# A change to a kernel

A Trainium2 kernel in raw Bass. Each change is traced through the code before it is run; then its result is given, and at the end why.

## The inputs

From the reference program:

~~~python
D_MODEL = 1024
BATCH = 1
SEQ = 256
DEPTH = 2
CHUNK = 64
Q_BLOCK = 128
MEM_LEN = 256
A_HEADS = 8
A_HEAD_DIM = 64
A_LEFT_CHUNKS = 8
A_BAND = (A_LEFT_CHUNKS + 1) * CHUNK
A_REL_MIN = -(CHUNK - 1)
A_REL_MAX = 256
A_REL_SIZE = A_REL_MAX - A_REL_MIN + 1
B_HEADS = 8
B_Q_LORA = 384
B_KV_LORA = 256
B_NOPE = 64
B_ROPE = 32
B_V = 64
ROPE_BASE = 10000.0
C_HEADS = 8
C_HEAD_DIM = 64
N_BRANCHES = 3
BRANCH_WIDTH = 512
A_COLS = 3 * A_HEADS * A_HEAD_DIM
B_COLS = B_Q_LORA + B_KV_LORA + B_ROPE
C_COLS = 3 * C_HEADS * C_HEAD_DIM
GATE_COLS = N_BRANCHES * D_MODEL
IN_COLS = A_COLS + B_COLS + C_COLS + C_HEADS + GATE_COLS
XA_HEADS = 4
XA_HEAD_DIM = 128
FFN_HIDDEN = ((8 * D_MODEL // 3 + 255) // 256) * 256
LN_EPS = 1e-5
RMS_EPS = 1e-6
CTX_LEN = 256
GRID_W = 64
A_WIDTH = 512
A_GROUPS = 4
CHUNK_2 = 128
B_QK_DIM = 64
B_V_DIM = 2 * B_QK_DIM
B_WIDTH = B_HEADS * B_V_DIM
QK_COLS = 2 * B_HEADS * B_QK_DIM
ROPE_THETA = 10000.0
C_WIDTH = 512
CONV_W = 3
N_BRANCH = 3
A_U = 0
def setup_inputs(seed=0):
    out = dict(first_inputs(seed))
    for name, value in second_inputs(seed + 1).items():
        if name != "x":
            out[name + "_2"] = value
    return out
def setup_inputs(seed=0):
    import zlib
    import numpy as np
    out = dict(_drawn_inputs(seed))
    spreads = {}
    factors = {'b_gate': 8.0,
     'b_q_norm': 8.0,
     'b_kv_norm': 8.0,
     'norm1_g_2': 4.497,
     'norm2_g_2': 18.791,
     'sgu_ln_g_2': 49.944,
     'sgu_b_2': 49.648,
     'q_norm_g_2': 29.551,
     'k_norm_g_2': 34.774,
     'lam_q1_2': 3.299,
     'lam_k1_2': 200.0,
     'lam_q2_2': 6.346,
     'lam_k2_2': 200.0,
     'subln_g_2': 200.0,
     'ffn_conv_b_2': 20.447}
    for name, (base, spread) in spreads.items():
        noise = np.random.default_rng([zlib.crc32(name.encode()), seed]).standard_normal(out[name].shape)
        drawn = base * np.exp(spread * noise) if base else spread * noise
        out[name] = __import__('jax').numpy.asarray(drawn.astype(out[name].dtype))
    for name, factor in factors.items():
        out[name] = (out[name] * factor).astype(out[name].dtype)
    return out
~~~

## The kernel

This version passes the check below. Parts that the changes do not touch are left out, as marked.

~~~python
from collections import Counter
from contextlib import ExitStack, contextmanager
import concourse.bass as bass
from concourse import mybir
F32, F32R, I32, BF16 = mybir.dt.float32, mybir.dt.float32r, mybir.dt.int32, mybir.dt.bfloat16
ALU, ACT, AX = mybir.AluOpType, mybir.ActivationFunctionType, mybir.AxisListType
P, D, T, L = 128, 1024, 256, 2
KD = D // P
CH = 512
SLOTS, UNIT = 4, 1024
FFN = 2816
NCH = FFN // 256
# ... lines 13 to 17 left out
QL, KVL, NH = 384, 256, 8
# ... lines 19 to 21 left out
P2 = dict(norm1=0, norm2=8, sgu_g=16, q_g=20, k_g=21, sub_g=22, conv=23, ffn_conv=35, ada_b=211)
NP2 = 259
# ... lines 24 to 38 left out
    def next(self, sem, n=1, view=""):
        self.seen[(sem.name, view)] += n
        return self.value((sem.name, view))
    def ahead(self, sem, n=1, view=""):
        value = self.next(sem, n, view)
        self.seen[(sem.name, view)] -= n
        return value
    def skip(self, sem, n=1, view=""):
        self.seen[(sem.name, view)] += n
    @contextmanager
    def loop(self, count):
        me = (self.name, self.n)
        self.n += 1
        before = Counter(self.seen)
        with self.eng.Fori(0, count) as i:
            self.loops.append((i, self.strides.get(me, {})))
            yield i
            self.loops.pop()
        per = {k: v - before[k] for k, v in self.seen.items() if v != before[k]}
        self.found[me] = per
        for k, v in per.items():
            self.seen[k] = before[k] + v * count
def at(start, n):
    return slice(start, start + n) if isinstance(start, int) else bass.ds(start, n)
def build(nc, a, strides):
    found = {}
    with ExitStack() as ctx:
        def sb(name, words, dt=F32, parts=P):
            return ctx.enter_context(nc.sbuf_tensor(name, [parts, words], dt))
        x = sb("x", KD * T)
        in_hi, in_lo = sb("in_hi", KD * T, F32R), sb("in_lo", KD * T, F32R)
        Z = sb("Z", 72 * T)
        br_hi, br_lo = sb("br_hi", 16 * T, F32R), sb("br_lo", 16 * T, F32R)
        raw = [sb(f"raw{i}", UNIT) for i in range(SLOTS)]
# ... lines 73 to 75 left out
        probs = sb("probs", 4 * CH)
        ytok = sb("ytok", 2 * T)
        c1, c2 = sb("c1", NC1), sb("c2", NC2 + 4)
        cosE, sinE = sb("cosE", T), sb("sinE", T)
        par1_all, par1 = sb("par1_all", L * NP1), sb("par1", NP1)
        par2_all, par2 = sb("par2_all", L * NP2), sb("par2", NP2)
        mods_all, mod = sb("mods_all", L * 48 * 2), sb("mod", 48)
        mscale = sb("mscale", 16)
        silc = sb("silc", 16)
        small = sb("small", 256)
# ... lines 86 to 90 left out
        lin = ctx.enter_context(nc.psum_tensor("lin", [P, 2, 2 * CH], F32))
        aux = ctx.enter_context(nc.psum_tensor("aux", [P, 4, CH], F32))
        def sem(name):
            return ctx.enter_context(nc.semaphore(name))
        raw_free = sem("raw_free")
        hi_ready = sem("hi_ready")
        lo_ready = sem("lo_ready")
        units_used = sem("units_used")
        x_ready = sem("x_ready")
        x_hi = sem("x_hi")
        inputs_ready = sem("inputs_ready")
# ... lines 102 to 109 left out
        proj_ready = sem("proj_ready")
# ... lines 111 to 158 left out
        yb_norm = sem("yb_norm")
        yb_trans = sem("yb_trans")
        yb_hi = sem("yb_hi")
# ... lines 162 to 167 stand in the diff
        c_landed = sem("c_landed")
        pos_landed = sem("pos_landed")
        zconst_landed = sem("zconst_landed")
        rope_ang = sem("rope_ang")
        rope_sin = sem("rope_sin")
        setup_done = sem("setup_done")
        landed = [ctx.enter_context(nc.semaphore(f"landed{i}")) for i in range(SLOTS)]
        lin_free = [ctx.enter_context(nc.semaphore(f"lin_free{i}")) for i in range(2)]
        def zt(i, n=1):
            return Z[:, i * T:(i + n) * T]
# ... lines 178 to 188 left out
        def chunk_units(unit, view, k, kn, kper, c, width=CH):
            for j in range(0, kn, kper):
                unit(view[:, at(k + j, kper), at(c, width)])
# ... lines 192 to 194 left out
        def ffn_units(unit, loop, gu, down, l):
# ... lines 196 to 204 left out
                down_pair(2 * i)
                gate_up(2 * i + 2)
                down_pair(2 * i + 1)
# ... lines 208 to 214 stand in the diff
            chunk_units(unit, w_in1, k, KD, 2, B_COL)
            chunk_units(unit, w_in1, k, KD, 4, B_COL + CH, 160)
            for j in range(3):
                chunk_units(unit, w_in1, k, KD, 2, C_COL + j * CH)
            chunk_units(unit, w_in1, k, KD, 4, F_COL, NH)
            for j in range(4):
# ... lines 221 to 226 stand in the diff
                    chunk_units(unit, w_in1, k, KD, 2, d * CH + (GATE_COL + n * D))
                    chunk_units(unit, wbr, l * 12 + n * 4, 4, 1, d * CH)
            wide_units(unit, kview(a["w_mix_out"]), k, KD)
            for j in range(2):
                chunk_units(unit, kview(a["xa_w_kv"]), k, KD, 2, j * CH)
            chunk_units(unit, kview(a["xa_w_q"]), k, KD, 2, 0)
            wide_units(unit, kview(a["xa_w_o"]), l * 4, 4)
            ffn_units(unit, loop, gu1, kview(a["ffn_w_down"]), l)
        def second_units(unit, loop, l):
# ... lines 236 to 242 left out
            with loop(2) as d:
                for n, (k0, kn, kper) in enumerate(br):
                    chunk_units(unit, w_in2, k, KD, 2, d * CH + (GATE2_COL + n * D))
                    chunk_units(unit, mix, l * 24 + k0, kn, kper, d * CH)
            wide_units(unit, mix, l * 24, KD)
            ffn_units(unit, loop, gu2, kview(a["ffn_down_2"]), l)
# ... lines 249 to 270 stand in the diff
            def load(src):
                slot = n[0] % SLOTS
                n[0] += 1
                dst = raw[slot][:, 0:src.free_size()].rearrange("p (k c) -> p k c", k=src.shape[1])
                sp.dma_start(dst, src).then_inc(landed[slot], 16)
            ada = kview(a["ada_w_2"])
            def load_ada(src):
# ... lines 278 to 303 stand in the diff
                n[0] += 1
# ... lines 305 to 311 stand in the diff
            n = [0]
            ident, ones = c1[:, 0:128], c1[:, 128:256]
            def tile(buf, i, n=1):
                return buf[:, i * T:(i + n) * T]
# ... lines 316 to 321 stand in the diff
                pe.matmul(out, wh, xh, start=start, stop=False, skip_group_check=True)
                pe.matmul(out, wh, xl, start=False, stop=False, skip_group_check=True)
                return pe.matmul(out, wl, xh, start=False, stop=stop, skip_group_check=True)
            def feature_chunk(p, kn, kper, base=0, src=None, width=CH, tiles=((0, P), (P, P), (2 * P, P), (3 * P, P))):
                xh, xl = src or (in_hi, in_lo)
                pe.wait_ge(lin_free[p], t.next(lin_free[p]))
                for k0 in range(0, kn, kper):
# ... lines 329 to 334 left out
                    mm.then_inc(units_used, 1)
# ... lines 336 to 339 left out
            def token_chunk(p, src=None):
                xh, xl = src or (in_hi, in_lo)
                pe.wait_ge(lin_free[p], t.next(lin_free[p]))
# ... lines 343 to 366 left out
            def ffn():
# ... lines 368 to 370 left out
                def down(hp):
                    pe.wait_ge(hid_lo, t.next(hid_lo))
                    for k in range(2):
# ... lines 374 to 378 left out
                        mm.then_inc(units_used, 1)
# ... lines 380 to 386 left out
                for k in range(2):
                    for half in range(2):
# ... lines 389 to 393 left out
                        mm.then_inc(units_used, 1)
            def merge(bases, kns, ready, n):
                with t.loop(2):
                    for br in range(3):
                        feature_chunk(0, KD, 2)
# ... lines 399 to 405 stand in the diff
                        pe.wait_ge(bias_landed, t.ahead(bias_landed, 32))
                        pe.wait_ge(rope_done, t.ahead(rope_done))
                        pe.wait_ge(ftok_read, t.ahead(ftok_read))
                    pe.wait_ge(staged, t.next(staged))
                    for s in range(2):
                        for tt in range(2):
                            out = aux[:, s, tt * T:(tt + 1) * T]
                            mm = pe.matmul(out, q_st[0:rows, s * T + tt * P:s * T + (tt + 1) * P],
                                           k_st[0:rows, s * 2 * T:s * 2 * T + T], start=True, stop=not rel)
                            if rel:
                                mm = pe.matmul(out, c1[:, C1["flip"]:C1["flip"] + P],
# ... lines 417 to 422 stand in the diff
                        pe.wait_ge(exp_done, t.next(exp_done))
                        for tt in range(2):
                            for kt in range(2):
# ... lines 426 to 431 stand in the diff
                    values(pair, 1, vbase, dv)
                    pe.wait_ge(y_tok_ready, t.next(y_tok_ready))
                    w = 2 * dv // P
# ... lines 435 to 448 left out
            def first_layer():
                pe.wait_ge(inputs_ready, t.next(inputs_ready))
# ... lines 451 to 502 left out
                pe.wait_ge(lin_free[0], t.next(lin_free[0]))
                pe.wait_ge(lin_free[1], t.next(lin_free[1]))
# ... lines 505 to 523 left out
                head_pairs(4, 64, 8, 64, True)
                t.skip(bias_landed, 32)
                t.skip(rope_done)
                t.skip(ftok_read)
                head_pairs(4, 96, 34, 64)
                head_pairs(4, 64, 46, 64)
                merge((0, 4, 8), (4, 4, 4), y_lo_done, 1)
                pe.wait_ge(inputs_ready, t.next(inputs_ready))
                wide(KD, (in_hi, in_lo))
                pe.wait_ge(inputs_ready, t.next(inputs_ready))
                feature_chunk(1, KD, 2, 0, (br_hi, br_lo))
                feature_mean(aux[:, 3, 0:T], x, resid_ready, mean_ready)
                token_chunk(0, (br_hi, br_lo))
# ... lines 537 to 543 stand in the diff
                feature_mean(aux[:, 3, T:2 * T], zt(32, 8), sq_ready, var_ready)
                pe.wait_ge(inputs_ready, t.next(inputs_ready))
                ffn()
                feature_mean(lin[:, 0, 0:T], x, resid_ready, mean_ready)
                feature_mean(lin[:, 0, T:2 * T], zt(32, 8), sq_ready, var_ready)
            def qk_norm_tiles(rotate):
                with t.loop(4):
                    pe.wait_ge(qk_sq, t.next(qk_sq))
                    pe.matmul(aux[:, 2, :], c2[:, C2["blk"]:C2["blk"] + P], probs[:, 0:CH],
                              start=True, stop=True).then_inc(qk_ss, 1)
                    if rotate:
                        pe.wait_ge(qk_norm, t.next(qk_norm))
                        pe.matmul(aux[:, 3, :], c2[:, C2["perm"]:C2["perm"] + P], probs[:, CH:2 * CH],
                                  start=True, stop=True).then_inc(qk_swap, 1)
# ... lines 558 to 578 left out
            def second_layer(kts, rotate):
# ... lines 580 to 591 left out
                pe.wait_ge(lin_free[1], t.next(lin_free[1]))
# ... lines 593 to 602 left out
                pe.wait_ge(lin_free[0], t.next(lin_free[0]))
                pe.wait_ge(lin_free[1], t.next(lin_free[1]))
# ... lines 605 to 611 left out
                pe.wait_ge(inputs_ready, t.next(inputs_ready))
                wide(KD, (in_hi, in_lo))
                feature_mean(aux[:, 3, 0:T], zt(0, 8), sq_ready, var_ready)
                pe.wait_ge(inputs_ready, t.next(inputs_ready))
# ... lines 616 to 637 stand in the diff
            feature_chunk(0, KD, 2)
            feature_chunk(1, KD, 2)
# ... lines 640 to 649 stand in the diff
        def _(act):
            t = Count(act, "act", strides, found)
            n = [0]
            def hi_parts(count):
                for _ in range(count):
                    slot = n[0] % SLOTS
                    n[0] += 1
                    act.wait_ge(landed[slot], t.next(landed[slot], 16))
                    act.wait_ge(units_used, t.next(units_used))
                    act.activation(whi[slot][:, :], raw[slot][:, :], ACT.Copy).then_inc(hi_ready, 1)
            def chunk_done(units):
                hi_parts(units)
                act.wait_ge(units_used, t.next(units_used, units, "done"))
# ... lines 663 to 665 left out
            def evacuate(p, units, dst, src=None, func=ACT.Copy):
                chunk_done(units)
                act.activation(dst, lin[:, p, :] if src is None else src, func).then_inc(lin_free[p], 1)
            def input_hi(dst, src):
                act.wait_ge(x_ready, t.next(x_ready))
                act.activation(dst, src, ACT.Copy).then_inc(x_hi, 1)
            def root(dst, src, done, scale, e):
                act.activation(dst, src, ACT.Sqrt, bias=eps[0:dst.shape[0], e:e + 1], scale=scale).then_inc(done, 1)
# ... lines 674 to 680 left out
            def head_pairs(pairs, masked):
                with t.loop(pairs):
                    for s in range(2):
                        act.wait_ge(maxed, t.next(maxed))
                        for tt in range(2):
                            c, o = 2 * s + tt, slice(s * CH + tt * T, s * CH + (tt + 1) * T)
                            act.activation(probs[:, o], probs[:, o] if masked else aux[:, s, tt * T:(tt + 1) * T], ACT.Exp,
                                           bias=small[:, 132 + c:133 + c], accum_out=small[:, 136 + c:137 + c])
                        act.drain().then_inc(exp_done, 1)
                    for s in range(2):
                        act.wait_ge(trans_done, t.next(trans_done))
                        act.activation(probs[:, (2 + s) * CH:(3 + s) * CH], aux[:, 2, :], ACT.Copy).then_inc(pt_ready, 1)
            def gates(bias):
                with t.loop(2):
                    if bias:
                        act.wait_ge(gate_bias, t.next(gate_bias))
                    for br in range(3):
                        chunk_done(4)
                        if bias:
                            for j in range(4):
                                i = act.activation(zt(4 * br + j), lin[:, 0, j * T:(j + 1) * T], ACT.Sigmoid,
                                                   bias=gbias[:, 4 * br + j:4 * br + j + 1])
# ... lines 703 to 724 left out
            def first_layer(l):
                for tt in range(2):
                    src = a["rel"][at(l * NH, NH), :]
                    win = bass.AP(src.tensor, src.offset + (129 - tt * P), [[1, P], [2 * T, NH], [1, T]])
                    act.dma_start(zt(50 + tt * NH, NH).rearrange("p (h t) -> p h t", h=NH), win).then_inc(bias_landed, 16)
# ... lines 730 to 746 left out
                act.activation(small[:, 64:80], small[:, 48:64], ACT.Exp, scale=-1.0)
                act.drain()
                act.activation(small[:, 80:96], small[:, 64:80], ACT.Ln, bias=eps[:, 2:3]).then_inc(f_log, 1)
                for half in range(2):
# ... lines 751 to 757 stand in the diff
                                   ACT.Copy).then_inc(lin_free[0], 1)
# ... lines 759 to 764 stand in the diff
                act.wait_ge(mem_landed, t.next(mem_landed, 16))
                act.activation(br_hi[:, 0:8 * T], zt(20, 8), ACT.Copy).then_inc(x_hi, 1)
# ... lines 767 to 772 left out
                act.drain().then_inc(proj_ready, 1)
# ... lines 774 to 788 left out
            def qk_norm_tiles(first):
                with t.loop(4) as i:
                    act.activation(probs[:, 0:CH], zdyn(i * 2 + first, 2), ACT.Square).then_inc(qk_sq, 1)
                    act.wait_ge(qk_ss, t.next(qk_ss))
                    root(q_st[:, :], aux[:, 2, :], qk_std, 1.0 / 64, 1)
                    act.wait_ge(qk_done, t.next(qk_done))
# ... lines 795 to 797 left out
            def diff_heads(kts):
                with t.loop(4):
                    for s in range(2):
                        for tt in range(2):
                            act.wait_ge(maxed, t.next(maxed))
                            for m in range(2):
                                act.activation(probs[:, m * CH:m * CH + kts * P], aux[:, m, 0:kts * P], ACT.Exp,
                                               bias=small[:, 132 + m:133 + m], accum_out=small[:, 136 + m:137 + m])
# ... lines 806 to 809 left out
            def second_layer(l, kts, rotate):
# ... lines 811 to 825 left out
                act.drain().then_inc(proj_ready, 1)
# ... lines 827 to 836 left out
                act.activation(small[:, 176:192], small[:, 160:176], ACT.Sqrt, scale=2.0 ** -16).then_inc(yb_std, 1)
                act.wait_ge(yb_trans, t.next(yb_trans))
                act.activation(br_hi[:, 4 * T:12 * T], lin[:, :, :].rearrange("p a b -> p (a b)"), ACT.Copy,
                               scale=small[:, 20:21]).then_inc(yb_hi, 1)
# ... lines 841 to 847 left out
                act.wait_ge(resid2, t.next(resid2))
            for p in range(2):
# ... lines 850 to 861 stand in the diff
            evacuate(1, 4, zt(20, 4))
            evacuate(0, 4, zt(24, 4))
            evacuate(1, 4, zt(28, 4))
# ... lines 865 to 879 stand in the diff
        def _(dve):
            t = Count(dve, "dve", strides, found)
            settle = dve.drain
            def copy(dst, src):
                return dve.tensor_scalar(dst, src, 1.0, None, ALU.mult)
            def tt_(dst, a0, b0, op):
                return dve.tensor_tensor(dst, a0, b0, op)
            def skip(units):
                t.skip(units_used, units)
            def chunk_done(units):
                dve.wait_ge(units_used, t.next(units_used, units))
            def input_lo(dst, src, hi):
                dve.wait_ge(x_hi, t.next(x_hi))
                tt_(dst, src, hi.bitcast(F32), ALU.subtract).then_inc(inputs_ready, 1)
            def split(dst, src):
                hi, lo = dst
                settle().then_inc(x_ready, 1)
                input_lo(lo, src, hi)
            def pair(hi, lo, i, k):
                return hi[:, i * T:(i + k) * T], lo[:, i * T:(i + k) * T]
            linear_in = pair(in_hi, in_lo, 0, KD)
            def residual(units, src):
                chunk_done(units)
                for p in range(2):
                    xs = x[:, p * 4 * T:(p + 1) * 4 * T]
                    if src is None:
                        dve.scalar_tensor_tensor(xs, xs, ALPHA, lin[:, p, :], ALU.mult, ALU.add).then_inc(lin_free[p], 1)
# ... lines 907 to 909 left out
            def layer_norm(g, b, mean):
                dve.wait_ge(mean_ready, t.next(mean_ready))
                tt_(three(x[:, :], KD), three(x[:, :], KD), over(mean, KD), ALU.subtract).then_inc(centred, 1)
# ... lines 913 to 917 left out
                for k in range(KD):
                    xs = x[:, k * T:(k + 1) * T]
                    dve.tensor_scalar(xs, xs, par1[:, g + k:g + k + 1], par1[:, b + k:b + k + 1], ALU.mult, ALU.add)
# ... lines 921 to 927 stand in the diff
                    last.then_inc(staged, 1)
                    for s in range(2):
                        dve.wait_ge(scores_done, t.next(scores_done))
                        scores, src = probs[:, s * CH:(s + 1) * CH], aux[:, s, :]
                        if mask:
                            mask(i, s, scores, src)
                            settle()
                            src = scores
                        dve.tensor_reduce(small[:, 128 + 2 * s:130 + 2 * s], three(src, 2), AX.X, ALU.max)
                        settle()
                        dve.tensor_scalar(small[:, 132 + 2 * s:134 + 2 * s], small[:, 128 + 2 * s:130 + 2 * s], -1.0, None,
                                          ALU.mult).then_inc(maxed, 1)
                    dve.wait_ge(exp_done, t.next(exp_done, 2))
                    dve.reciprocal(small[:, 140:144], small[:, 136:140])
                    settle()
                    dve.wait_ge(pv_done, t.next(pv_done, 2))
                    for s in range(2):
                        last = tt_(three(ytok[:, :], 2)[:, :, s * dv:(s + 1) * dv],
                                   three(aux[:, 3, s * 2 * dv:(s + 1) * 2 * dv], 2),
                                   small[:, 140 + 2 * s:142 + 2 * s].unsqueeze(2).to_broadcast([P, 2, dv]), ALU.mult)
                    last.then_inc(y_tok_ready, 1)
                    dve.wait_ge(y_trans_done, t.next(y_trans_done))
                    w = 2 * dv // P
                    hi, lo = (b[:, at(i * (w * T) + y * T, w * T)] for b in (br_hi, br_lo))
# ... lines 952 to 957 stand in the diff
                    return stage_half(kd, i + k, s, 1.0)
                return stage
            def stage_latent(i, s, qd, kd):
                dve.tensor_scalar(qd[0:96, :], zdyn(i * 2 + (18 + s), 1, 0, 96), 96 ** -0.5, None, ALU.mult)
                return copy(kd[0:96, :], zdyn(i * 2 + (26 + s), 1, 0, 96))
            def stage_memory(i, s, qd, kd):
                dve.wait_ge(proj_ready, t.ahead(proj_ready))
# ... lines 965 to 967 left out
            def mask_chunks(i, s, dst, src):
                tt_(dst, src, chunk_mask, ALU.add)
            def mask_forget(i, s, dst, src):
                bias = three(zt(50, 16), 2)[:, :, at(i * (2 * T) + s * T, T)]
                tt_(three(dst, 2), three(src, 2), bias, ALU.subtract)
            def merge(acc, tmp):
                with t.loop(2) as d:
                    if acc == 40:
                        copy(gbias[:, :], par1[:, at(d * 12 + P1["b_gate"], 12)]).then_inc(gate_bias, 1)
                    out = zdyn(d * 4 + acc, 4)
                    for br in range(3):
                        dve.wait_ge(gates_ready, t.next(gates_ready))
                        chunk_done(8)
                        tt_(out if br == 0 else zt(tmp, 4), lin[:, 1, :], zt(4 * br, 4), ALU.mult).then_inc(lin_free[1], 1)
# ... lines 982 to 986 left out
            def ffn(conv):
                def hidden(p, units, j):
                    if conv:
# ... lines 990 to 1003 left out
                        for c in range(4):
                            last = dve.scalar_tensor_tensor(o[c][:, 0:T - 1], u[c][:, 1:T], w[c][:, 2:3], o[c][:, 0:T - 1],
# ... lines 1006 to 1027 left out
            def first_layer(l):
# ... lines 1029 to 1045 left out
                tt_(av, v, nv, ALU.max).then_inc(f_abs, 1)
# ... lines 1047 to 1049 left out
                tt_(lf, small[:, 208:224], ln, ALU.subtract).then_inc(logf_ready, 1)
                dve.wait_ge(f_bc, t.next(f_bc))
                copy(small[:, 112:128], aux[:, 3, 0:16]).then_inc(ftok_read, 1)
                dve.wait_ge(rope_swap, t.next(rope_swap))
                dve.wait_ge(proj_ready, t.next(proj_ready))
# ... lines 1055 to 1058 left out
                tt_(kr, probs[64:96, 0:T], probs[64:96, T:2 * T], ALU.add).then_inc(rope_done, 1)
                settle()
                dve.tensor_scalar(three(Z[64:96, 26 * T:34 * T], NH), over(kr, NH, 32), 1.0, None, ALU.mult)
                with t.loop(4) as i:
                    q = zdyn(i * 2 + 18, 2, 0, 96)
                    tt_(three(probs[0:96, CH:2 * CH], 2), three(q, 2), over(cosE[0:96, :], 2, 96), ALU.mult)
                    dve.wait_ge(rope_swap, t.next(rope_swap))
                    tt_(three(probs[0:96, 0:CH], 2), three(aux[0:96, 2, :], 2), over(sinE[0:96, :], 2, 96), ALU.mult)
# ... lines 1067 to 1083 stand in the diff
                residual(8, None)
                layer_norm(P1["ln_mix_g"], P1["ln_mix_b"], aux[:, 3, 0:T])
                head_pairs(2, stage_memory, P, None, 0)
                t.skip(proj_ready)
# ... lines 1088 to 1092 left out
            def layer_params(l, stream):
                copy(par2[:, :], par2_all[:, at(l * NP2, NP2)])
                copy(mod[:, :], mods_all[:, :].rearrange("p (t s) -> p t s", s=2)[:, at(l * 48, 48), stream])
                settle()
                for i, (sc, g) in enumerate(((8, P2["norm1"]), (32, P2["norm2"]))):
                    dve.scalar_tensor_tensor(mscale[:, 8 * i:8 * i + 8], mod[:, sc:sc + 8], 1.0, par2[:, g:g + 8],
                                             ALU.add, ALU.mult)
                settle()
            def rms_modulate(i, shift):
                dve.wait_ge(std_ready, t.next(std_ready))
                dve.reciprocal(q_st[:, 0:T], q_st[:, 0:T])
                settle()
                tt_(three(zt(8, 8), KD), three(x[:, :], KD), over(q_st[:, 0:T], KD), ALU.mult)
                settle()
                for k in range(KD):
                    dve.tensor_scalar(zt(8 + k), zt(8 + k), mscale[:, 8 * i + k:8 * i + k + 1], mod[:, shift + k:shift + k + 1],
                                      ALU.mult, ALU.add)
                split(linear_in, zt(8, 8))
# ... lines 1111 to 1119 left out
            def qk_norm_tiles(first, gain, rotate):
                g = par2[:, gain:gain + 1]
                cos, sin = c2[:, C2["cos"]:C2["cos"] + T], c2[:, C2["sin"]:C2["sin"] + T]
                with t.loop(4) as i:
                    z = zdyn(i * 2 + first, 2)
                    dve.wait_ge(qk_std, t.next(qk_std))
                    dve.reciprocal(q_st[:, :], q_st[:, :])
                    settle()
                    if not rotate:
                        dve.scalar_tensor_tensor(z, z, g, q_st[:, :], ALU.mult, ALU.mult)
                    else:
                        qn, sw = probs[:, CH:2 * CH], probs[:, 2 * CH:3 * CH]
                        dve.scalar_tensor_tensor(qn, z, g, q_st[:, :], ALU.mult, ALU.mult).then_inc(qk_norm, 1)
                        settle()
                        dve.wait_ge(qk_swap, t.next(qk_swap))
                        tt_(three(sw, 2), three(aux[:, 3, :], 2), over(sin, 2), ALU.mult)
                        tt_(three(qn, 2), three(qn, 2), over(cos, 2), ALU.mult)
                        settle()
                        tt_(z, qn, sw, ALU.add)
                    settle().then_inc(qk_done, 1)
            def diff_heads(kts):
                ratio = small[:, 144:146]
                with t.loop(4) as i:
                    if kts == 4:
                        dve.wait_ge(kv_landed, t.ahead(kv_landed, 16))
                    for s in range(2):
                        for m in range(2):
                            stage_half(q_st[:, m * T:(m + 1) * T], i + (8 + 4 * m), s, 64 ** -0.5)
                            last = stage_half(k_st[:, m * CH:m * CH + T], i + (16 + 4 * m), s, 1.0)
                            if kts == 4:
                                last = stage_half(k_st[:, m * CH + T:(m + 1) * CH], i + (44 + 4 * m), s, 1.0)
# ... lines 1151 to 1169 left out
            def second_layer(l, stream, kts, rotate):
# ... lines 1171 to 1209 left out
                for tt in range(2):
                    vt = zt(4 + 2 * tt, 2)
                    last = dve.tensor_scalar(vt, vt, small[:, 40 + 2 * tt:41 + 2 * tt], small[:, 14 + tt:15 + tt],
# ... lines 1213 to 1216 left out
                for g in range(4):
                    last = dve.scalar_tensor_tensor(three(zt(4 + g), 2), three(lin[:, 1, g * T:(g + 1) * T], 2),
# ... lines 1219 to 1226 left out
                qk_norm_tiles(16, P2["k_g"], rotate)
# ... lines 1228 to 1248 left out
                tt_(y, y, r.unsqueeze(2).to_broadcast([P, 16, P]), ALU.mult).then_inc(yb_norm, 1)
                dve.wait_ge(yb_hi, t.next(yb_hi))
                for p in range(2):
                    o = slice((4 + 4 * p) * T, (8 + 4 * p) * T)
                    dve.scalar_tensor_tensor(br_lo[:, o], lin[:, p, :], small[:, 20:21], br_hi[:, o].bitcast(F32),
                                             ALU.mult, ALU.subtract).then_inc(lin_free[p], 1)
                settle().then_inc(inputs_ready, 1)
# ... lines 1256 to 1266 left out
            dve.sem_inc(y_lo_done, 1)
            t.skip(units_used, SLOTS)
            t.skip(raw_free, SLOTS)
# ... lines 1270 to 1289 stand in the diff
            settle()
            dve.tensor_scalar(ang, ang, c1[0:96, C1["invf"]:C1["invf"] + 1], None, ALU.mult)
# ... lines 1292 to 1295 left out
            def wrapped(src, quarter, table):
# ... lines 1297 to 1309 left out
                dve.tensor_scalar(r, r, -3.1415925, None, ALU.max).then_inc(rope_ang, 1)
                dve.wait_ge(rope_sin, t.next(rope_sin))
# ... lines 1312 to 1322 stand in the diff
    return found
def tiles(v):
    return v.reshape(v.shape[:-1] + (-1, P)).swapaxes(-1, -2)
def shape_constants():
    import numpy as np
    i = np.arange(P)
    c1 = np.zeros((P, NC1), np.float32)
# ... lines 1330 to 1338 left out
    c1[64:96, C1["invf"]] = np.tile(invf, 2)
# ... lines 1340 to 1357 left out
def kernel(**inputs):
# ... lines 1359 to 1364 left out
    c1, cz, c2 = shape_constants()
# ... lines 1366 to 1372 left out
    par2 = np.concatenate([tiles(v["norm1_g_2"]), tiles(v["norm2_g_2"]), tiles(v["sgu_ln_g_2"])] + twice
                          + [tiles(v["subln_g_2"]), conv, taps, tiles(v["ada_b_2"])], -1)
    rel = np.zeros((L * NH, 2 * T), np.float32)
    rel[:, :v["a_rel_bias"].shape[-1]] = v["a_rel_bias"].reshape(L * NH, -1)[:, ::-1]
    data = dict(
        x_t=feature_major(v["x"]), ctx_t=feature_major(v["ctx_2"]), mem_t=feature_major(v["mem"]),
        positions=v["positions"], const1=c1, const_z=cz, const2=c2,
        par1=par1.transpose(1, 0, 2).reshape(P, L * NP1), par2=par2.transpose(1, 0, 2).reshape(P, L * NP2),
        c_pair=np.stack([tiles(v["c_2"][0]), tiles(v["c_ctx_2"])], -1).reshape(P, 2 * KD),
# ... lines 1382 to 1391 left out
    def program(strides):
        nc = bacc.Bacc("TRN2", target_bir_lowering=False, num_devices=1)
# ... lines 1394 to 1399 stand in the diff
    nc, _ = program(strides)
    r = run(nc, [{f"in_{n}": np.ascontiguousarray(w) for n, w in data.items()}], core_ids=[0])
    out = np.asarray(r.results[0]["out_x"])
    return out.reshape(P, KD, T).transpose(2, 1, 0).reshape(1, T, D)
~~~

## The check

Each version is built for the chip and then run in the instruction-level simulator with its race detector on. The run must end, and the outputs must be finite and agree with the reference within bounds. A version can fail by a data race, a semaphore race, a deadlock, NaN or inf, wrong values, a read of memory that it has not written, or a refusal by the build. The simulator fills memory that was never written with NaN and refuses most reads of bytes that still belong to an earlier tile.

## Change 1, to the kernel above

~~~diff
--- before.py
+++ after.py
@@ -162,6 +162,8 @@
         out_ready = sem("out_ready")
         out_sent = sem("out_sent")
         x_landed = sem("x_landed")
+        x_done = sem("x_done")
+        x_stored = sem("x_stored")
         const_landed = sem("const_landed")
         par_landed = sem("par_landed")
         bf_landed = sem("bf_landed")
@@ -208,7 +210,7 @@
             for k in range(2):
                 for half in range(2):
                     unit(down[:, at(l * (2 * NCH) + 2 * (NCH - 1) + k, 1), half * CH:(half + 1) * CH])
-        def first_units(unit, loop, l):
+        def first_units(unit, loop, l, modulation):
             k = l * KD
             for j in range(3):
                 chunk_units(unit, w_in1, k, KD, 2, A_COL + j * CH)
@@ -221,6 +223,7 @@
                 unit(kview(a["b_w_uq"])[:, at(l * 3, 3), j * 192:(j + 1) * 192])
             for j in range(4):
                 unit(kview(a["b_w_ukv"])[:, at(l * 2, 2), j * 256:(j + 1) * 256])
+            modulation(l)
             wbr = kview(a["w_branch"])
             with loop(2) as d:
                 for n in range(3):
@@ -249,22 +252,22 @@
         def context_kv_units(unit, l):
             for j in range(4):
                 chunk_units(unit, w_in2, l * KD, KD, 2, QK_COL + 2 * CH + j * CH)
-        def all_units(unit, loop):
+        def all_units(unit, loop, modulation):
+            with loop(L) as l:
+                first_units(unit, loop, l, modulation)
             second_units(unit, loop, 0)
             context_kv_units(unit, 1)
-            with loop(L) as l:
-                first_units(unit, loop, l)
             with loop(L) as l:
                 second_units(unit, loop, l)
             for _ in range(SLOTS):
                 unit(w_in2[:, 0:2, 0:CH])
-        ADA_UNITS = L * 12 * 4
+        ADA_UNITS = 3 * 4 * 4
         @block.sync
         def _(sp):
             t = Count(sp, "sp", strides, found)
-            for dst, src, sem in ((silc[:, :], a["c_pair"], c_landed), (par2_all[:, :], a["par2"], par_landed),
+            for dst, src, sem in ((x[:, :], a["x_t"], x_landed), (silc[:, :], a["c_pair"], c_landed), (par2_all[:, :], a["par2"], par_landed),
                                   (par1_all[:, :], a["par1"], par_landed), (c2[:, :], a["const2"], const_landed),
-                                  (c1[:, :], a["const1"], const_landed), (x[:, :], a["ctx_t"], x_landed)):
+                                  (c1[:, :], a["const1"], const_landed)):
                 sp.dma_start(dst, src).then_inc(sem, 16)
             sp.dma_start(bforget[:, :], a["b_forget"].unsqueeze(0).to_broadcast([P, L * NH])).then_inc(bf_landed, 16)
             n = [0]
@@ -278,26 +281,33 @@
                 sp.wait_ge(raw_free, t.next(raw_free))
                 sp.wait_ge(raw_free, 1)
                 load(src)
-            for l in range(L):
-                with t.loop(12) as j:
-                    chunk_units(load_ada, ada, l * KD, KD, 2, j * CH)
-            first = [SLOTS]
+            after_modulation = [0]
+            def load_modulation(l):
+                for _ in range(SLOTS):
+                    sp.wait_ge(lo_ready, t.next(lo_ready))
+                sp.wait_ge(lo_ready, 1)
+                for part in range(3):
+                    with t.loop(4) as j:
+                        chunk_units(load_ada, ada, l * KD, KD, 2, j * CH + part * 4 * CH)
+                after_modulation[0] = SLOTS
             def load_weight(src):
-                if first[0]:
-                    first[0] -= 1
-                    sp.wait_ge(raw_free, t.next(raw_free))
+                if after_modulation[0]:
+                    k = SLOTS + 1 - after_modulation[0]
+                    after_modulation[0] -= 1
+                    sp.wait_ge(raw_free, t.ahead(raw_free, k))
+                    sp.wait_ge(raw_free, 1)
                 else:
                     sp.wait_ge(lo_ready, t.next(lo_ready))
                     sp.wait_ge(lo_ready, 1)
                 load(src)
-            all_units(load_weight, t.loop)
+            all_units(load_weight, t.loop, load_modulation)
             sp.wait_ge(out_ready, t.next(out_ready))
             sp.dma_start(a["out"], x[:, :]).then_inc(out_sent, 16)
             sp.wait_ge(out_sent, t.next(out_sent, 16))
         @block.gpsimd
         def _(pool):
             t = Count(pool, "pool", strides, found)
-            pool.wait_ge(raw_free, SLOTS + ADA_UNITS)
+            pool.sem_inc(lo_ready, SLOTS)
             n = [0]
             def lo_part(src):
                 slot = n[0] % SLOTS
@@ -305,7 +315,7 @@
                 pool.wait_ge(hi_ready, t.next(hi_ready))
                 pool.tensor_tensor(wlo[slot][:, :], raw[slot][:, :], whi[slot][:, :].bitcast(F32),
                                    ALU.subtract).then_inc(lo_ready, 1)
-            all_units(lo_part, t.loop)
+            all_units(lo_part, t.loop, lambda l: None)
         @block.tensor
         def _(pe):
             t = Count(pe, "pe", strides, found)
@@ -316,6 +326,7 @@
             def next_unit():
                 slot = n[0] % SLOTS
                 n[0] += 1
+                t.skip(landed[slot], 16)
                 pe.wait_ge(lo_ready, t.next(lo_ready))
                 return whi[slot], wlo[slot]
             def product(out, wh, wl, xh, xl, start, stop):
@@ -399,7 +410,20 @@
                         if br == 0:
                             pe.wait_ge(ready, t.ahead(ready, n))
                         feature_chunk(1, kns[br], kns[br] // 4, bases[br], (br_hi, br_lo))
-            def head_pairs(pairs, rows, vbase, dv, rel=False):
+            def modulation(units):
+                if units[0] == 0:
+                    pe.wait_ge(lin_free[0], t.next(lin_free[0]))
+                for u in units:
+                    slot = n[0] % SLOTS
+                    n[0] += 1
+                    pe.wait_ge(landed[slot], t.next(landed[slot], 16))
+                    for k in (2 * u, 2 * u + 1):
+                        for j in range(4):
+                            c = (k - 2 * u) * CH + j * P
+                            mm = pe.matmul(lin[:, 0, 2 * j:2 * j + 2], raw[slot][:, c:c + P], silc[:, 2 * k:2 * k + 2],
+                                           start=(k == 0 and j == 0), stop=(k == KD - 1), skip_group_check=True)
+                    mm.then_inc(raw_free, 1)
+            def head_pairs(pairs, rows, vbase, dv, rel=False, mod=True):
                 with t.loop(pairs) as pair:
                     pe.wait_ge(y_lo_done, t.next(y_lo_done))
                     if rel:
@@ -417,6 +441,8 @@
                                                Z[:, at(pair * (2 * T) + (50 * T + tt * NH * T + s * T), T)],
                                                start=False, stop=True)
                         mm.then_inc(scores_done, 1)
+                    if mod:
+                        modulation((0, 1))
                     for s in range(2):
                         if s == 1:
                             pe.wait_ge(pt_ready, t.next(pt_ready))
@@ -426,6 +452,8 @@
                                 mm = pe.transpose(aux[:, 2, kt * T + tt * P:kt * T + (tt + 1) * P],
                                                   probs[:, s * CH + tt * T + kt * P:s * CH + tt * T + (kt + 1) * P], ident)
                         mm.then_inc(trans_done, 1)
+                        if mod and s == 0:
+                            modulation((2, 3))
                         if s == 1:
                             values(pair, 0, vbase, dv)
                     pe.wait_ge(pt_ready, t.next(pt_ready))
@@ -537,7 +565,7 @@
                 feature_mean(aux[:, 3, T:2 * T], zt(32, 8), sq_ready, var_ready)
                 pe.wait_ge(inputs_ready, t.next(inputs_ready))
                 feature_chunk(1, KD, 2)
-                head_pairs(2, P, 28, P)
+                head_pairs(2, P, 28, P, mod=False)
                 pe.wait_ge(y_lo_done, t.ahead(y_lo_done))
                 wide(4, (br_hi, br_lo))
                 feature_mean(aux[:, 3, 0:T], x, resid_ready, mean_ready)
@@ -616,22 +644,14 @@
                 ffn()
             pe.sem_inc(raw_free, SLOTS)
             pe.sem_inc(units_used, SLOTS)
+            t.skip(lo_ready, SLOTS)
             pe.wait_ge(setup_done, t.next(setup_done))
             pe.wait_ge(const_landed, t.next(const_landed, 32))
             pe.wait_ge(silu_c, t.next(silu_c))
-            for l in range(L):
-                with t.loop(12):
-                    pe.wait_ge(lin_free[0], t.next(lin_free[0]))
-                    for k0 in range(0, KD, 2):
-                        slot = n[0] % SLOTS
-                        n[0] += 1
-                        pe.wait_ge(landed[slot], t.next(landed[slot], 16))
-                        for k in range(k0, k0 + 2):
-                            for j in range(4):
-                                c = (k - k0) * CH + j * P
-                                mm = pe.matmul(lin[:, 0, 2 * j:2 * j + 2], raw[slot][:, c:c + P], silc[:, 2 * k:2 * k + 2],
-                                               start=(k == 0 and j == 0), stop=(k == KD - 1), skip_group_check=True)
-                        mm.then_inc(raw_free, 1)
+            pe.wait_ge(zconst_landed, t.next(zconst_landed, 16))
+            with t.loop(L):
+                first_layer()
+            t.skip(inputs_ready)
             second_layer(2, False)
             feature_mean(aux[:, 3, 0:T], zt(0, 8), sq_ready, var_ready)
             pe.wait_ge(inputs_ready, t.next(inputs_ready))
@@ -640,10 +660,6 @@
             token_chunk(0)
             token_chunk(1)
             qk_norm_tiles(False)
-            pe.wait_ge(zconst_landed, t.next(zconst_landed, 16))
-            with t.loop(L):
-                first_layer()
-            t.skip(inputs_ready)
             with t.loop(L):
                 second_layer(4, True)
         @block.scalar
@@ -751,7 +767,7 @@
                     p = 1 - half
                     evacuate(p, 2, Z[0:96, (18 + 4 * half) * T:(22 + 4 * half) * T], lin[0:96, p, :])
                 for half in range(2):
-                    chunk_done(2)
+                    act.wait_ge(units_used, t.next(units_used, 2, "done"))
                     act.activation(Z[0:64, (26 + 4 * half) * T:(30 + 4 * half) * T], lin[0:64, 1, :],
                                    ACT.Copy).then_inc(lin_free[1], 1)
                     act.activation(three2(zt(34, 4))[:, :, half * T:(half + 1) * T], three2(lin[:, 0, :])[:, :, 0:T],
@@ -759,6 +775,9 @@
                 act.drain().then_inc(proj_ready, 1)
                 for _ in range(3):
                     head_pairs(4, True)
+                for sl in range(SLOTS):
+                    t.skip(landed[sl], 16 * ADA_UNITS // SLOTS)
+                hi_parts(SLOTS)
                 act.dma_start(zt(20, 8), a["mem_t"]).then_inc(mem_landed, 16)
                 gates(True)
                 input_hi(in_hi[:, :], zt(40, 8))
@@ -850,12 +869,22 @@
                 act.sem_inc(lin_free[p], 1)
             act.wait_ge(c_landed, t.next(c_landed, 16))
             act.activation(silc[:, :], silc[:, :], ACT.Silu).then_inc(silu_c, 1)
-            for sl in range(SLOTS):
-                t.skip(landed[sl], 16 * ADA_UNITS // SLOTS)
             t.skip(units_used, SLOTS, "done")
+            act.dma_start(zt(66, 4), a["const_z"]).then_inc(zconst_landed, 16)
+            act.dma_start(ytok[0:96, 0:T].bitcast(I32), a["positions"].to_broadcast([96, T])).then_inc(pos_landed, 16)
             act.wait_ge(setup_done, t.next(setup_done))
+            input_hi(in_hi[:, :], x[:, :])
             hi_parts(SLOTS)
-            act.wait_ge(x_landed, t.next(x_landed, 16))
+            for table in (sinE, cosE):
+                act.wait_ge(rope_ang, t.next(rope_ang))
+                act.activation(table[0:96, :], probs[0:96, 0:T], ACT.Sin).then_inc(rope_sin, 1)
+            with t.loop(L) as l:
+                first_layer(l)
+            act.wait_ge(x_done, t.next(x_done))
+            act.dma_start(a["x_store"], x[:, :]).then_inc(x_stored, 16)
+            act.wait_ge(x_stored, t.next(x_stored, 16))
+            act.dma_start(x[:, :], a["ctx_t"]).then_inc(x_landed, 16)
+            act.wait_ge(x_landed, t.next(x_landed, 32))
             second_layer(0, 2, False)
             rms_squares()
             evacuate(0, 4, zt(16, 4))
@@ -865,15 +894,8 @@
             act.drain().then_inc(proj_ready, 1)
             qk_norm_tiles(16)
             store_kv(1)
-            act.dma_start(x[:, :], a["x_t"]).then_inc(x_landed, 16)
-            act.dma_start(zt(66, 4), a["const_z"]).then_inc(zconst_landed, 16)
-            act.dma_start(ytok[0:96, 0:T].bitcast(I32), a["positions"].to_broadcast([96, T])).then_inc(pos_landed, 16)
-            for _ in range(2):
-                act.wait_ge(rope_ang, t.next(rope_ang))
-                act.activation(sinE[0:96, :] if _ == 0 else cosE[0:96, :], probs[0:96, 0:T], ACT.Sin).then_inc(rope_sin, 1)
-            input_hi(in_hi[:, :], x[:, :])
-            with t.loop(L) as l:
-                first_layer(l)
+            act.dma_start(x[:, :], a["x_store"]).then_inc(x_landed, 16)
+            act.wait_ge(x_landed, t.next(x_landed, 16))
             with t.loop(L) as l:
                 second_layer(l, 4, True)
         @block.vector
@@ -921,7 +943,7 @@
                 split(linear_in, x[:, :])
             def stage_half(dst, tile, s, scale):
                 return dve.tensor_scalar(dst[0:64, :], zdyn(tile, 1, 64 * s, 64 * s + 64), scale, None, ALU.mult)
-            def head_pairs(pairs, stage, dv, mask, y):
+            def head_pairs(pairs, stage, dv, mask, y, mods=None):
                 with t.loop(pairs) as i:
                     for s in range(2):
                         last = stage(i, s, q_st[:, s * T:(s + 1) * T], k_st[:, s * 2 * T:s * 2 * T + T])
@@ -952,6 +974,13 @@
                     copy(hi, aux[:, 0, 0:w * T])
                     settle()
                     tt_(lo, aux[:, 0, 0:w * T], hi.bitcast(F32), ALU.subtract).then_inc(y_lo_done, 1)
+                    if mods:
+                        l, part = mods
+                        dve.wait_ge(raw_free, t.next(raw_free, 4))
+                        bias = par2_all[:, at(i * 4 + (l * NP2 + (P2["ada_b"] + part * 16)), 4)]
+                        tt_(mods_all[:, at(i * 8 + (l * 96 + part * 32), 8)].rearrange("p (t s) -> p t s", s=2),
+                            lin[:, 0, 0:8].rearrange("p (t s) -> p t s", s=2),
+                            bias.unsqueeze(2).to_broadcast([P, 4, 2]), ALU.add).then_inc(lin_free[0], 1)
             def stage_paired(q, k):
                 def stage(i, s, qd, kd):
                     stage_half(qd, i + q, s, 64 ** -0.5)
@@ -1067,17 +1096,18 @@
                     settle()
                     tt_(q, probs[0:96, 0:CH], probs[0:96, CH:2 * CH], ALU.add).then_inc(rope_done, 1)
                     settle()
-                head_pairs(4, stage_paired(0, 4), 64, mask_chunks, 0)
-                head_pairs(4, stage_latent, 64, mask_chunks, 4)
+                copy(zt(12, 4), lin[:, 0, :]).then_inc(lin_free[0], 1)
+                copy(zt(16, 2), lin[:, 1, 0:2 * T])
+                copy(zt(70, 2), lin[:, 1, 2 * T:4 * T]).then_inc(lin_free[1], 1)
+                head_pairs(4, stage_paired(0, 4), 64, mask_chunks, 0, (l, 0))
+                head_pairs(4, stage_latent, 64, mask_chunks, 4, (l, 1))
                 for tt in range(2):
                     for h in range(NH):
-                        fk = lin[:, h // 4, (h % 4) * T:(h % 4 + 1) * T]
-                        last = dve.scalar_tensor_tensor(zt(50 + tt * NH + h), fk, small[:, 112 + tt * NH + h:113 + tt * NH + h],
+                        fk = zt(12 + h if h < 6 else 64 + h)
+                        dve.scalar_tensor_tensor(zt(50 + tt * NH + h), fk, small[:, 112 + tt * NH + h:113 + tt * NH + h],
                                                         zt(68 + tt), ALU.subtract, ALU.subtract)
-                        if tt == 1 and h % 4 == 3:
-                            last.then_inc(lin_free[h // 4], 1)
-                settle()
-                head_pairs(4, stage_paired(38, 42), 64, mask_forget, 8)
+                settle()
+                head_pairs(4, stage_paired(38, 42), 64, mask_forget, 8, (l, 2))
                 skip(40)
                 merge(40, 36)
                 input_lo(br_lo[:, 0:8 * T], zt(20, 8), br_hi[:, 0:8 * T])
@@ -1270,20 +1300,8 @@
             dve.wait_ge(par_landed, t.next(par_landed, 32))
             dve.wait_ge(bf_landed, t.next(bf_landed, 16))
             dve.wait_ge(const_landed, t.next(const_landed, 32))
-            for l in range(L):
-                with t.loop(12) as j:
-                    dve.wait_ge(raw_free, t.next(raw_free, 4))
-                    b = par2_all[:, at(j * 4 + (l * NP2 + P2["ada_b"]), 4)].unsqueeze(2).to_broadcast([P, 4, 2])
-                    tt_(mods_all[:, at(j * 8 + l * 96, 8)].rearrange("p (t s) -> p t s", s=2),
-                        lin[:, 0, 0:8].rearrange("p (t s) -> p t s", s=2), b, ALU.add).then_inc(lin_free[0], 1)
-            settle()
             dve.wait_ge(x_landed, t.next(x_landed, 16))
-            second_layer(0, 1, 2, False)
-            layer_params(1, 1)
-            rms_modulate(0, 0)
-            skip(16)
-            dve.wait_ge(proj_ready, t.next(proj_ready))
-            qk_norm_tiles(16, P2["k_g"], False)
+            split(linear_in, x[:, :])
             dve.wait_ge(pos_landed, t.next(pos_landed, 16))
             ang, turns, r = probs[0:96, T:2 * T], probs[0:96, 2 * T:3 * T], probs[0:96, 0:T]
             dve.tensor_copy(ang, ytok[0:96, 0:T].bitcast(I32))
@@ -1312,11 +1330,18 @@
             wrapped(ang, 0.0, sinE)
             dve.tensor_scalar(sinE[0:96, :], sinE[0:96, :], c1[0:96, C1["sign"]:C1["sign"] + 1], None, ALU.mult)
             wrapped(ang, 0.25, cosE)
-            dve.wait_ge(x_landed, t.next(x_landed, 16))
             dve.wait_ge(zconst_landed, t.next(zconst_landed, 16))
-            split(linear_in, x[:, :])
             with t.loop(L) as l:
                 first_layer(l)
+            settle().then_inc(x_done, 1)
+            dve.wait_ge(x_landed, t.next(x_landed, 16))
+            second_layer(0, 1, 2, False)
+            layer_params(1, 1)
+            rms_modulate(0, 0)
+            skip(16)
+            dve.wait_ge(proj_ready, t.next(proj_ready))
+            qk_norm_tiles(16, P2["k_g"], False)
+            dve.wait_ge(x_landed, t.next(x_landed, 16))
             with t.loop(L) as l:
                 second_layer(l, 0, 4, True)
             settle().then_inc(out_ready, 1)
@@ -1394,6 +1419,7 @@
         args = {n: nc.dram_tensor(f"in_{n}", w.shape, mybir.dt.from_np(w.dtype), kind="ExternalInput").ap()
                 for n, w in data.items()}
         args["out"] = nc.dram_tensor("out_x", (P, KD * T), F32, kind="ExternalOutput").ap()
+        args["x_store"] = nc.dram_tensor("x_store", (P, KD * T), F32, kind="Internal").ap()
         args["kv_store"] = nc.dram_tensor("kv_store", (L * P, 16 * T), F32, kind="Internal").ap()
         return nc, build(nc, args, strides)
     strides = program({})[1]
~~~

### Trace

1. The diff in order.
- Two semaphores, `x_done` and `x_stored`.
- `first_units` takes `modulation`, called after the 40th unit and before `with loop(2) as d`.
- `all_units` runs the first layers first. `ADA_UNITS` becomes 48.
- SP loads `x_t` first. `load_modulation` and `after_modulation` replace the ada preamble and `first`.
- Pool: `sem_inc(lo_ready, SLOTS)` replaces the raw_free wait. PE `next_unit` skips a landed count.
- PE `modulation` writes `lin[:, 0, 0:8]` (lin's first bank) inside head pairs. PE setup skips lo_ready and reorders layers.
- ACT: `chunk_done(2)` becomes a bare wait, a `hi_parts(SLOTS)` is added after the heads, and x is stored and reloaded.
- DVE: lin is copied to Z tiles 12-17 and 70-71, `mods_all` is written per pair, and layers are reordered.
- New DRAM tensor `x_store`.

2. Is the x traffic ordered? DVE does `settle().then_inc(x_done, 1)`. ACT waits for it, stores x, waits for `x_stored` 16, then loads ctx into x. SP's load brings x_landed to 16, ctx to 32 and the reload to 48. DVE waits 16, 32, 48. ACT waits 32 (`t.next(x_landed, 32)` from zero), then 48. Each DMA is awaited before the next, as the Trainium skill's DMA page demands for dependent transfers. `x_store` is written before it is read. This place closes.

3. Do the forget-bias copies keep their heads? `copy(zt(12, 4), lin[:, 0, :])` puts heads 0-3 in tiles 12-15. Heads 4,5 go to 16,17 and heads 6,7 to 70,71. The read `12 + h if h < 6 else 64 + h` gives 12..17, 70, 71. Z has 72 tiles, so 71 is in bounds. The constants sit at 66-69 and stay untouched. The matmuls that fill lin lie in left-out lines 505-523. DVE has by then passed `f_bc` and all the `rope_swap` waits, and nothing printed contradicts the order.

4. Do modulation's lin accesses balance? Per pair PE waits one lin_free[0] when `units[0] == 0`, and DVE increments it once after `raw_free` advances by 4. Twelve waits and twelve increments, with the copy's increment taking the place of the old bias release. DVE skipped SLOTS, so its first wait is raw_free >= 8, which is 4 primed plus 4 units. Part 2, pair 3, writes mods at l*96 + 64 + 24, eight words, ending at l*96 + 96. Bias tiles end at 48. The counts agree. The aux banks are separate from lin's.

5. Slot alignment of the ring. Units before modulation: A 12, B 4 + 2, C 12, F 2, up-projections 4 + 4, in all 40. Then 48 ada units. Both are multiples of 4, so slots agree between SP, PE, ACT and Pool. ACT skips 16*48/4 = 192 per landed slot, which equals 12 loads of 16. ACT's look-ahead of four hi parts is withheld before the heads by the bare waits, and `hi_parts(SLOTS)` restores it.

6. SP waits into modulation, layer 0. Unit u waits lo_ready >= u + 1, and Pool primes 4, so unit 4 needs unit 0's lo part. After 40 units seen is 40. `load_modulation` waits 41..44; value 44 means all 40 lo parts are done, so raw is wholly free. Ada unit 4 waits raw_free >= 5, which is PE's use of ada unit 0. After 48 ada units raw_free's seen is 48. This entrance is sound.

7. SP waits out of modulation. `after_modulation[0] = SLOTS`, then `k = SLOTS + 1 - after_modulation[0]` gives 1, 2, 3, 4, so the next four traced calls wait raw_free >= 49, 50, 51, 52. PE reaches 52 after ada unit 47, so weight units 40..43 in slots 0..3 overwrite freed ada data. Unit 44 then waits lo_ready >= 45, the lo part of unit 40. For the first execution this is right.

8. Question: which code holds those four calls? Right after `modulation(l)` come `wbr = ...` and `with loop(2) as d:`, then `for n in range(3)` and `chunk_units(unit, w_in1, k, KD, 2, d * CH + (GATE_COL + n * D))`. For SP `loop` is `t.loop`, which emits `self.eng.Fori(0, count)` and traces its body once. The branch `if after_modulation[0]` is decided in Python during that single trace. The first four units of the body therefore wait on raw_free on trip d=1 as well as d=0.

9. Trip d=0 by number. The body has 3*(4 + 4) = 24 units, 40..63. Units 40..43 wait raw_free. Units 44..63 wait lo_ready 45..64. The last wait, 64, means lo parts 0..59 are done. The loop records 20 lo_ready counts per trip, not 24.

10. Trip d=1. Units 64..67 go to slots 0..3. Their waits are `t.ahead(raw_free, k)`, and raw_free does not advance in this loop, so 49..52 are already met, and `raw_free, 1` too. SP issues unit 64's DMA into `raw[0]` directly after unit 63's. Raw[0] still belongs to unit 60, whose lo part would need lo_ready >= 65. Only 64 has been demanded. Unit 68 then waits 65 where it needs 69, so the deficit continues.

11. Can another wait protect `raw[0]`? SP's only waits here are those in `load_weight`; `load` itself waits for nothing. ACT reads raw[0] for unit 60 after `landed[0]`, and Pool reads it again in `lo_part`; neither signals SP except through lo_ready. The Trainium skill's DMA page says two DMAs on one queue are not ordered, so even unit 60's landing precedes unit 64's write by nothing. Two transfers in flight may also both feed landed[0], which makes ACT's wait ambiguous, a secondary semaphore fault. The removed `first = [SLOTS]` served the run's opening units; its replacement sits at the head of a hardware loop.

12. Weighing. The missing lo_ready wait in trip 1 is present on every schedule: raw[0..3] are rewritten by DMA unordered with units 60..63's loads and with their ACT and Pool readers. The landed ambiguity and wrong products come from the same gap but behind the conflicting write. No earlier fault appeared in modulation, x storage or the lin copies. The expected report is a data race on `raw` in the first layer's merge loop.

Verdict before the run: it fails with a data race (chance of passing: 6 in 100).

### Result

The version failed with a data race.

~~~text
RaceCondition: Single-core race (core 0)
WRITE(raw0) without proper synchronization with prior op READ(raw0) which is Pool instruction #66, but this WRITE is only synchronized with Pool instructions through #65. The current op is SDMA packets on HWDGE queue of SP (qSPDynamicHW) engines 0,1,2,3,4,5,6,7,8,9,10,11,12,13,14,15 (#119 on engine 0).
Prior Instruction I-3412 :  PL TensorTensor wait:S[hi_ready]>=R[Pool_tmp_3409] out=[dt.float32r@wlo0_set:[[1024, 128], [1, 1024]]] in=[dt.float32@raw0_set:[[1024, 128], [1, 1024]], dt.float32@whi0_set:[[1024, 128], [1, 1024]]] op=AluOpType.subtract  update:S[lo_ready]++1
Current Instruction I-669 :  SP DMACopy out=[dt.float32@raw0_set:[[1024, 128], [512, 2], [1, 512]], R64[SP_bcreg0_lo:SP_bcreg0_hi]] in=[dt.float32@in_w_in_set:R[SP_tmp_667][[6824, 128], [873472, 2], [1, 512]], R64[SP_bcreg0_lo:SP_bcreg0_hi]] queue=qSPDynamicHW mode=Copy oob_is_err=True cce_op=AluOpType.bypass single_packet=False ant_dge_precooked=True  update:S[landed0]+=16
~~~

## Trying a fix

Steps 8 to 10 name the fault: SP's I-669 refills `raw0` without awaiting Pool's I-3412, so Pool #66 lies beyond the ordered #65. The `raw_free` drain belongs once per layer, ahead of the merge loop; every weight unit must count its own `lo_ready`.

~~~diff
--- before.py
+++ after.py
@@ -282,22 +282,15 @@
                 sp.wait_ge(raw_free, 1)
                 load(src)
-            after_modulation = [0]
             def load_modulation(l):
-                for _ in range(SLOTS):
-                    sp.wait_ge(lo_ready, t.next(lo_ready))
+                sp.wait_ge(lo_ready, t.ahead(lo_ready, SLOTS))
                 sp.wait_ge(lo_ready, 1)
                 for part in range(3):
                     with t.loop(4) as j:
                         chunk_units(load_ada, ada, l * KD, KD, 2, j * CH + part * 4 * CH)
-                after_modulation[0] = SLOTS
+                sp.wait_ge(raw_free, t.ahead(raw_free, SLOTS))
+                sp.wait_ge(raw_free, 1)
             def load_weight(src):
-                if after_modulation[0]:
-                    k = SLOTS + 1 - after_modulation[0]
-                    after_modulation[0] -= 1
-                    sp.wait_ge(raw_free, t.ahead(raw_free, k))
-                    sp.wait_ge(raw_free, 1)
-                else:
-                    sp.wait_ge(lo_ready, t.next(lo_ready))
-                    sp.wait_ge(lo_ready, 1)
+                sp.wait_ge(lo_ready, t.next(lo_ready))
+                sp.wait_ge(lo_ready, 1)
                 load(src)
             all_units(load_weight, t.loop, load_modulation)
~~~

Before modulation SP waits for lo_ready 44 without counting it; afterwards raw_free 52 frees all slots. Units 40 to 43 then need 41 to 44, already met, and unit 64 needs 65, the lo part of unit 60. The stride becomes 24 per trip. PE's ada units need no later weight, so no deadlock is expected. The chief risk is a hidden fault in the reordered second layers, whose code is mostly left out. Chance of passing: 77 in 100.

The patched version passed the check.

The run confirms that the patch cures the race: both trips of the merge loop now count 24 on `lo_ready`. It was not run on a chip. "must" is too strong: units 40 to 43 could keep `raw_free` waits if traced outside the loop. Unit 40 now awaits 52, where 49 frees its slot, so overlap with ada units 45 to 47 is given up. The forecast's values are layer 0's.

## Why change 1 failed

Rule, from the code: a hardware loop's body is traced once, so a choice made in Python holds for every trip, and each trip needs waits that cover the last readers, on other engines, of the slots it refills. Before the change `first` chose only the run's opening weight units, and all later weight loads counted on `lo_ready`.

A chip could be harmed. The Trainium skill's overview says engines order themselves only through semaphores, and its DMA page that a DMA's semaphore wait sits on the issuing sequencer; none here covers the read.

The trace in hindsight. Steps 8 to 10 decided it. Step 3 rested partly on left-out lines, the matmuls that fill `lin`; the patched version keeps those copies and passed, so the simulator shows no fault there. Steps 2, 4 and 5 also concern code that it keeps. The second fault that step 11 names, two transfers feeding `landed[0]` at once, was not reported. It comes from the same missing wait and goes with it: each weight load now follows its slot's last reader, the previous lo part or, for units 40 to 43, PE's use of the ada units. The failing version on a chip: not run.

To carry over. When a Python-side counter or flag chooses which semaphore a load waits on, check whether the chosen calls fall inside a hardware loop whose body is traced once. If they do, run the second trip's wait values against the slot's last reader.
